# A change to a kernel

A Trainium2 kernel in raw Bass. Each change is traced through the code before it is run; then its result is given, and at the end why.

## The inputs

From the reference program:

~~~python
D_MODEL = 1024
BATCH = 1
SEQ = 256
DEPTH = 1
HEAD_DIM = 64
DSWA_PATTERNS = ((128, 1), (512, 4), (2048, 16))
DSWA_HEADS_PER_GROUP = 4
DSWA_GROUPS = len(DSWA_PATTERNS)
DSWA_HEADS = DSWA_GROUPS * DSWA_HEADS_PER_GROUP
FOX_HEADS = 8
ATTN_BLOCK = 128
NUM_BUCKETS = 32
MAX_DISTANCE = 2048
N_EXPERTS = 32
TOP_K = 4
D_FF_EXPERT = D_MODEL
SWIGLU_LIMIT = 7.0
SWIGLU_ALPHA = 1.702
EXPERT_BLOCK = 256
RMS_EPS = 1e-6
NEG_INF = -1e30
DSWA_WIDTH = DSWA_HEADS * HEAD_DIM
DSWA_OUT_WIDTH = DSWA_HEADS_PER_GROUP * HEAD_DIM
FOX_WIDTH = FOX_HEADS * HEAD_DIM
IN_PROJ_WIDTH = 3 * DSWA_WIDTH + 3 * FOX_WIDTH + FOX_HEADS + 2 * D_MODEL
kernel_name = "hybrid_dilated_fox_moe_layer"
_drawn_inputs = setup_inputs
def setup_inputs(seed: int = 0) -> dict:
    key = jax.random.key(seed)
    ks = jax.random.split(key, 20)
    f32 = jnp.float32
    nrm = lambda k, shape, s: jax.random.normal(k, shape, f32) * s
    return {
        "x": nrm(ks[0], (BATCH, SEQ, D_MODEL), 1.0),
        "ln1_g": 1.0 + nrm(ks[1], (DEPTH, D_MODEL), 0.02),
        "w_in": nrm(ks[2], (DEPTH, D_MODEL, IN_PROJ_WIDTH), D_MODEL ** -0.5),
        "b_forget": jnp.linspace(1.0, 6.0, FOX_HEADS, dtype=f32)[None, :] + nrm(ks[3], (DEPTH, FOX_HEADS), 0.1),
        "b_gate": nrm(ks[4], (DEPTH, 2 * D_MODEL), 0.1),
        "q_norm_a": 1.0 + nrm(ks[5], (DEPTH, HEAD_DIM), 0.02),
        "k_norm_a": 1.0 + nrm(ks[6], (DEPTH, HEAD_DIM), 0.02),
        "q_norm_b": 1.0 + nrm(ks[7], (DEPTH, HEAD_DIM), 0.02),
        "k_norm_b": 1.0 + nrm(ks[8], (DEPTH, HEAD_DIM), 0.02),
        "rel_bias": nrm(ks[9], (NUM_BUCKETS, DSWA_HEADS), 0.5),
        "w_branch_a": nrm(ks[10], (DEPTH, DSWA_OUT_WIDTH, D_MODEL), DSWA_OUT_WIDTH ** -0.5),
        "w_branch_b": nrm(ks[11], (DEPTH, FOX_WIDTH, D_MODEL), FOX_WIDTH ** -0.5),
        "w_out": nrm(ks[12], (DEPTH, D_MODEL, D_MODEL), D_MODEL ** -0.5),
        "ln2_g": 1.0 + nrm(ks[13], (DEPTH, D_MODEL), 0.02),
        "w_router": nrm(ks[14], (DEPTH, D_MODEL, N_EXPERTS), D_MODEL ** -0.5),
        "b_router": nrm(ks[15], (DEPTH, N_EXPERTS), 0.01),
        "w_gate_up": nrm(ks[16], (DEPTH, N_EXPERTS, D_MODEL, 2 * D_FF_EXPERT), D_MODEL ** -0.5),
        "b_gate_up": nrm(ks[17], (DEPTH, N_EXPERTS, 2 * D_FF_EXPERT), 0.01),
        "w_down": nrm(ks[18], (DEPTH, N_EXPERTS, D_FF_EXPERT, D_MODEL), D_FF_EXPERT ** -0.5),
        "b_down": nrm(ks[19], (DEPTH, N_EXPERTS, D_MODEL), 0.01),
    }
def setup_inputs(seed=0):
    import zlib
    import numpy as np
    out = dict(_drawn_inputs(seed))
    spreads = {}
    factors = {'ln1_g': 2.784,
     'b_gate': 2.881,
     'q_norm_a': 6.904,
     'k_norm_a': 4.896,
     'q_norm_b': 7.674,
     'k_norm_b': 3.592,
     'b_gate_up': 23.79,
     'b_down': 27.471,
     'ln2_g': 2.683,
     'b_router': 4.064}
    for name, (base, spread) in spreads.items():
        noise = np.random.default_rng([zlib.crc32(name.encode()), seed]).standard_normal(out[name].shape)
        drawn = base * np.exp(spread * noise) if base else spread * noise
        out[name] = __import__('jax').numpy.asarray(drawn.astype(out[name].dtype))
    for name, factor in factors.items():
        out[name] = (out[name] * factor).astype(out[name].dtype)
    return out
~~~

## The kernel

This version passes the check below. Parts that the changes do not touch are left out, as marked.

~~~python
from contextlib import ExitStack
import numpy as np
import concourse.bass as bass
from concourse import mybir
F32 = mybir.dt.float32
F32R = mybir.dt.float32r
I32 = mybir.dt.int32
U32 = mybir.dt.uint32
ALU = mybir.AluOpType
ACT = mybir.ActivationFunctionType
AX_X = mybir.AxisListType.X
P = 128
D = 1024
SEQ = 256
TT = SEQ // P
KB = D // P
HD = 64
GROUPS, SLOTHEADS = 3, 4
AH = GROUPS * SLOTHEADS
AW = AH * HD
FH = 8
FW = FH * HD
EPS = 1e-6
NEG = -1e30
NB = 32
NE = 32
TOPK = 4
LIMIT, ALPHA = 7.0, 1.702
SLOTS = 64
MAXPASS = SEQ // SLOTS
BIG = 10000.0
RING = 6
LEAD = 20
EXTRA = 3
PAIR = 3
SLOT = 4096
BANK = 512
QKW = 2 * AW + 2 * FW
VW = AW + FW
IN_CHUNKS = [
    (0, 512, [(0, 512, "qk", 0)]),
    (512, 512, [(0, 512, "qk", 512)]),
    (1024, 512, [(0, 512, "qk", 1024)]),
    (2048, 512, [(0, 256, "v", 512), (256, 256, "qk", 1536)]),
    (2560, 512, [(0, 512, "qk", 1792)]),
    (3072, 512, [(0, 256, "qk", 2304), (256, 256, "v", 768)]),
    (3584, 264, [(0, 256, "v", 1024), (256, 8, "f", 0)]),
    (1536, 512, [(0, 512, "v", 0)]),
    (3848, 512, [(0, 512, "g", 0)]),
    (4360, 512, [(0, 512, "g", 512)]),
    (4872, 512, [(0, 512, "g", 1024)]),
    (5384, 512, [(0, 512, "g", 1536)]),
]
NQK = 6
NIN = len(IN_CHUNKS)
NSMALL = 14
GATE0 = 8
QK_BATCHES = [(0, 4, 0), (4, 2, 0), (6, 4, 1), (10, 2, 1), (12, 4, 2), (16, 4, 3)]
FLIP_AT = 2
TOEP = 2 * P + P
PAIRS = ([("a", t, s) for t in range(TT) for s in (0, 2)]
         + [("b", t, s) for t in range(TT) for s in (0, 2, 4, 6)])
NPAIR = len(PAIRS)
NPA = 2 * TT
NU = 2 * NPAIR
NUA = 2 * NPA
def keys(p):
    return (PAIRS[p][1] + 1) * P
def width(p):
    return keys(p) * (GROUPS if PAIRS[p][0] == "a" else 1)
def blocks(p):
    kind, t, _ = PAIRS[p]
    return [(i, g, k) for i in range(2) for g in range(GROUPS if kind == "a" else 1) for k in range(t + 1)]
PIECES = [(p, blocks(p)[n:n + 4]) for p in range(NPAIR) for n in range(0, len(blocks(p)), 4)]
NGB = 2 * D // P
PER_GB = 3 * KB
FILLS = NGB * PER_GB
LATE = 24
SPLIT_POOL = 9
def attention_order():
    order, filled = [], 0
    def fill(count):
        nonlocal filled
        for n in range(min(count, FILLS - LATE - filled)):
            if n and filled % (2 * PER_GB) == 0:
                break
            order.append(("fill", filled))
            filled += 1
# ... lines 89 to 109 left out
ATTENTION = attention_order()
def build(nc, a, out):
    with ExitStack() as ctx:
        def sb(name, shape, dt=F32):
            return ctx.enter_context(nc.sbuf_tensor(name, shape, dt))
        def sem(name):
            return ctx.enter_context(nc.semaphore(name))
        def sb_split(name, n):
            t = sb(name, [P, n])
            return t, nc.alloc_sbuf_tensor_at(name + "_r", [P, n], F32R, offset=nc.sbuf_base - 4 * n)
        pairs_of = [sb_split(f"ring{i}", SLOT) for i in range(RING)]
        ring = [x[0] for x in pairs_of]
        ring_r = [x[1] for x in pairs_of]
        ps = [ctx.enter_context(nc.psum_tensor(f"ps{i}", [P, 2 * BANK], F32)) for i in range(4)]
        def bank(i):
            return ps[i // 2][:, (i % 2) * BANK:(i % 2 + 1) * BANK]
        xres_f, hT_lo_f = sb_split("xres", TT * D)
        xres = xres_f[:, :].rearrange("p (t d) -> p t d", t=TT)
        reg_n = sb("reg_n", [P, TT * D])
        reg_t, hT_hi_f = sb_split("reg_t", KB * SEQ)
        reg_a = sb("reg_a", [P, TT * QKW])
        reg_b = sb("reg_b", [P, TT * QKW])
        vals = sb("vals", [P, TT, VW])
        gates = sb("gates", [P, NGB, SEQ])
        reg_r = sb("reg_r", [P, AH * SEQ])
        slots = [r[:, :] for r in ring]
        slots += [reg_b[:, 0:SLOT], gates[:, :, :].rearrange("p j s -> p (j s)"), reg_a[:, 0:SLOT]]
        h = reg_n[:, :].rearrange("p (t d) -> p t d", t=TT)
        oflat = reg_n[:, :]
        o_a = oflat[:, 0:TT * SLOTHEADS * HD].rearrange("p (t d) -> p t d", t=TT)
        o_b = oflat[:, TT * SLOTHEADS * HD:TT * (SLOTHEADS * HD + FW)].rearrange("p (t d) -> p t d", t=TT)
        hn = h
        hT = xres_f[:, :].rearrange("p (k s) -> p k s", k=KB)
        hT_hi = hT_hi_f[:, :].rearrange("p (k s) -> p k s", k=KB)
        hT_lo = hT_lo_f[:, :].rearrange("p (k s) -> p k s", k=KB)
        qk = reg_a[:, :].rearrange("p (t d) -> p t d", t=TT)
        sq = reg_b[:, 2048:2048 + TT * BANK].rearrange("p (t d) -> p t d", t=TT)
        qkT = reg_b[:, :].rearrange("p (k s) -> p k s", k=QKW // P)
        mT = reg_n[:, :].rearrange("p (k s) -> p k s", k=KB)
        junk = reg_t[:, :].rearrange("p (t d) -> p t d", t=TT)
        bgu = reg_r[:, 0:2 * D]
        bdown = reg_r[:, 2 * D:3 * D]
        toep = reg_r[:, :].rearrange("p (h c) -> p h c", h=AH)
        prod = reg_a[:, 0:4 * SEQ].rearrange("p (i b s) -> p i b s", i=2, b=2)
        onehot = reg_b[0:NB, 0:TOEP]
        rmask = reg_b[0:AH, TOEP:2 * TOEP]
# ... lines 156 to 158 left out
        hw = TT * TOPK * NE
        oT = vflat[:, 0:6 * SEQ].rearrange("p (k s) -> p k s", k=6)
        x1T = vflat[:, 512:512 + KB * SEQ].rearrange("p (k s) -> p k s", k=KB)
        hit = vflat[:, 0:hw].rearrange("p (t k e) -> p t k e", t=TT, k=TOPK)
        ghit = vflat[:, hw:2 * hw].rearrange("p (t k e) -> p t k e", t=TT, k=TOPK)
        GT = vflat[0:NE, 2 * hw:2 * hw + SEQ]
        logits, mask, G, posm = (vflat[:, 3 * hw + i * TT * NE:3 * hw + (i + 1) * TT * NE]
                                 .rearrange("p (t e) -> p t e", t=TT) for i in range(4))
        at = [0]
        def take(n):
            at[0] += n
            assert at[0] <= TT * QKW
            return reg_a[:, at[0] - n:at[0]]
# ... lines 172 to 182 left out
        table = reg_b[:, SLOT + 264:SLOT + 264 + 5 * (MAXPASS * NE + 1)].rearrange("p (e c) -> p e c", c=5)
        zeros = h[:, 0, 0:SEQ]
        ident = sb("ident", [P, P])
        anti = sb("anti", [P, P])
        ones = sb("ones", [P, P])
        tri_le = sb("tri_le", [P, P])
        tri_lt = sb("tri_lt", [P, P])
        causal = sb("causal", [P, SEQ])
        iota_i = sb("iota_i", [P, P], I32)
        slot_no = sb("slot_no", [P, P])
        exp_i = sb("exp_i", [P, NE], I32)
        exp_no = sb("exp_no", [P, NE])
        thr_i = sb("thr_i", [P, MAXPASS - 1], I32)
        thr = sb("thr", [P, MAXPASS - 1])
        g1 = sb("g1", [P, KB])
        g2 = sb("g2", [P, KB])
        brow = sb("brow", [NGB + KB, P])
        bcol = sb("bcol", [P, NGB + KB])
        gain = sb("gain", [P, 4])
        fbias = sb("fbias", [P, FH])
        rbias = sb("rbias", [P, NE])
        wr = sb("wr", [P, KB, NE])
        stat = sb("stat", [P, 4, TT])
        ssq = sb("ssq", [P, TT, 2])
        qstat = sb("qstat", [P, 2, TT, QKW // HD])
        fz = sb("fz", [P, TT, FH])
        fw = sb("fw", [P, 3, TT, FH])
        logf = sb("logf", [P, TT, FH])
        cum = sb("cum", [P, TT, FH])
        negcT = sb("negcT", [FH, SEQ])
        amax = sb("amax", [P, NU])
        nmax = sb("nmax", [P, NU])
        den = sb("den", [P, NU])
        rden = sb("rden", [P, NU])
        top = sb("top", [P, TT, 8])
        topi = sb("topi", [P, TT, 8], U32)
        topf = sb("topf", [P, TT, TOPK])
        ntop = sb("ntop", [P, TT])
        egate = sb("egate", [P, TT, TOPK])
        esum = sb("esum", [P, TT])
        ersum = sb("ersum", [P, TT])
        cmax = sb("cmax", [P, 1])
        over = sb("over", [P, MAXPASS - 1])
        more = sb("more", [P, 1])
        counts = sb("counts", [P, 5], I32)
        scratch = nc.dram_tensor("rel_rows", [AH * TOEP], F32, kind="Internal")
        landed = [sem(f"landed{i}") for i in range(RING + EXTRA)]
        landed_half = sem("landed_half")
        used = sem("used")
        x_in = [sem(f"x_in{t}") for t in range(TT)]
        w0_tail = sem("w0_tail")
        g1_in, rel_op_in, small_in = sem("g1_in"), sem("rel_op_in"), sem("small_in")
        ebias_in, x2_in = sem("ebias_in"), sem("x2_in")
        consts = sem("consts")
        sq1, var1, std1, rstd1, h_ok, hT_ps, hT_raw = (sem(n) for n in (
            "sq1", "var1", "std1", "rstd1", "h_ok", "hT_ps", "hT_raw"))
        hT_hi_ok, hT_lo_ok = sem("hT_hi_ok"), sem("hT_lo_ok")
        w_hi, w_lo, pool_hi, pool_lo = sem("w_hi"), sem("w_lo"), sem("pool_hi"), sem("pool_lo")
        flip_ps, flip_ok = sem("flip_ps"), sem("flip_ok")
        gain_ok, rel_ps, rel_ok, rel_out, rel_in = (sem(n) for n in ("gain_ok", "rel_ps", "rel_ok", "rel_out", "rel_in"))
        proj, ev_act, ev_dve = sem("proj"), sem("ev_act"), sem("ev_dve")
        gate_ps, gate_raw, gate_ok = sem("gate_ps"), sem("gate_raw"), sem("gate_ok")
        bcol_ps, bcol_ok = sem("bcol_ps"), sem("bcol_ok")
        qsq, qsum, qvar, qstd, qrstd, qn = (sem(n) for n in ("qsq", "qsum", "qvar", "qstd", "qrstd", "qn"))
        qT_ps, qT_ok = sem("qT_ps"), sem("qT_ok")
        fstep, fexp, fln, logf_ok, cum_ps, cum_ok = (sem(n) for n in (
            "fstep", "fexp", "fln", "logf_ok", "cum_ps", "cum_ok"))
        sc_ps, sc_add, mx, nmx, pr_ok = (sem(n) for n in ("sc_ps", "sc_add", "mx", "nmx", "pr_ok"))
        pT_ps, pT_ok, pv, rden_ok, o_ok = (sem(n) for n in ("pT_ps", "pT_ok", "pv", "rden_ok", "o_ok"))
        oT_ps, oT_act, oT_dve, br_ps, br_mul = (sem(n) for n in ("oT_ps", "oT_act", "oT_dve", "br_ps", "br_mul"))
        mT_ok, wo_ps, x1_ok = sem("mT_ok"), sem("wo_ps"), sem("x1_ok")
        sq2, norm2, std2, hn_ok, x1T_ps, x1T_act, x1T_dve = (sem(n) for n in (
            "sq2", "norm2", "std2", "hn_ok", "x1T_ps", "x1T_act", "x1T_dve"))
        lg_ps, lg_ok, tops, topm, gexp2, rt, mask_ok = (sem(n) for n in (
            "lg_ps", "lg_ok", "tops", "topm", "gexp2", "rt", "mask_ok"))
        tot_ps = sem("tot_ps")
        pos_ps, GT_ps, GT_ok, tab_ok, cnt_ok = (sem(n) for n in ("pos_ps", "GT_ps", "GT_ok", "tab_ok", "cnt_ok"))
        zero_ok, wr_ok = sem("zero_ok"), sem("wr_ok")
        col_ok, pick_ok, gpick_ok, xg_ps, xg_ok, gp_ps, gp_ok = (sem(n) for n in (
            "col_ok", "pick_ok", "gpick_ok", "xg_ps", "xg_ok", "gp_ps", "gp_ok"))
        gu_ps, g_ok, sig_ok, u_ok, ug_ok, mid_ok, midT_ps, midT_ok = (sem(n) for n in (
            "gu_ps", "g_ok", "sig_ok", "u_ok", "ug_ok", "mid_ok", "midT_ps", "midT_ok"))
        dn_ps, yb_ok = sem("dn_ps"), sem("yb_ok")
        scat = [sem(f"scat{i}") for i in range(2 * TT)]
        fin, stored = sem("fin"), sem("stored")
        n_pre = NIN + 4
        def home(n):
            if n < NIN:
                return 2 * (n % PAIR), 16 * (n // PAIR + 1)
            s = n - NIN
            return s, (0 if s % 2 else 16 * (NIN // PAIR)) + (32 if s == 0 else 16)
        def rounded(n):
            return 2 * (n % PAIR) + 1
        pre_land = [max([home(n)[1] for n in range(n_pre) if home(n)[0] == s], default=0) for s in range(RING)]
        pre_land += [0] * EXTRA
        def in_chunk_read(eng, n):
            if n < GATE0:
                eng.wait_ge(proj, 2 * (n + 1))
            else:
                eng.wait_ge(gate_ps, 2 * (n - GATE0 + 1))
        def chunk_of(slot, n):
            w = IN_CHUNKS[n][1]
            return slot[:, 0:KB * w].rearrange("p (k c) -> p k c", k=KB)
        PER = 6
        def eslot(c, odd):
            return RING + c if odd and c < EXTRA else (n_pre + c) % RING
# ... lines 289 to 307 left out
        def eland(c):
            return 32 if c < 4 else 16
        block = ctx.enter_context(nc.Block())
        @block.sync
        def _(sp):
# ... lines 313 to 326 left out
            for n, (c0, w, _) in enumerate(IN_CHUNKS):
# ... lines 328 to 336 left out
                if n == PAIR:
                    sp.wait_ge(rel_ok, 1)
                    sp.dma_start(scratch.ap().rearrange("(h c) -> h c", h=AH), rrow).then_inc(rel_out, 16)
                    sp.wait_ge(rel_out, 16)
                    sp.dma_start(toep, bass.AP(scratch, 0, [[1, P], [TOEP, AH], [1, SEQ]])).then_inc(rel_in, 16)
            wbr = [(NIN, 0, a["w_branch_a"][0], 0, 2), (NIN, 2, a["w_branch_b"][0], 0, 2),
                   (NIN + 1, 0, a["w_branch_b"][0], 2, 2), (NIN + 2, 0, a["w_out"][0], 0, 4),
# ... lines 344 to 365 left out
            def load_first(t, e, odd):
                sp.wait_ge(used, t * 3 - 5)
                expert_load(sp, e, 0, odd)
                sp.wait_ge(gu_ps, t * 2 - 3)
                expert_load(sp, e, 1, odd)
                sp.wait_ge(used, t * 3 - 4)
                expert_load(sp, e, 2, odd)
            def load_last(t, e):
                sp.wait_ge(gu_ps, t * 2)
                expert_load(sp, e, 3, False)
                sp.wait_ge(used, t * 3)
                expert_load(sp, e, 4, False)
                sp.wait_ge(dn_ps, t)
                expert_load(sp, e, 5, False)
# ... lines 380 to 405 left out
        def _(pool):
            pool.memset(ones[:, :], 1.0).then_inc(consts, 1)
            pool.memset(zeros, 0.0).then_inc(consts, 1)
            pool.wait_ge(consts, 2)
# ... lines 410 to 415 left out
            pool.affine_select(out=causal[:, :], in_=zeros, compare_op=ALU.is_ge, fill=NEG, base=P,
                               pattern=[[-1, SEQ]], channel_multiplier=1).then_inc(consts, 1)
            pool.iota(iota_i[:, :], pattern=[[0, 2], [1, SLOTS]], base=0, channel_multiplier=0).then_inc(consts, 1)
            pool.iota(exp_i[:, :], pattern=[[1, NE]], base=0, channel_multiplier=0).then_inc(consts, 1)
# ... lines 420 to 426 left out
            for c in range(NQK):
                s0, w, _, d0 = [x for x in IN_CHUNKS[c][2] if x[2] == "qk"][0]
                for t in range(TT):
# ... lines 430 to 432 left out
                    q = qk[:, t, d0:d0 + w]
                    pool.tensor_tensor(sq[:, t, 0:w], q, q, ALU.mult).then_inc(qsq, 1)
            for c in range(SPLIT_POOL, NIN):
                s, count = home(c)
# ... lines 437 to 440 left out
                pool.tensor_tensor(chunk_of(ring_r[s], c), chunk_of(ring[s], c), chunk_of(ring_r[rounded(c)], c),
                                   ALU.subtract).then_inc(pool_lo, 1)
            for j in range(KB):
                pool.wait_ge(br_mul, j + 1)
# ... lines 445 to 470 left out
        def _(act):
# ... lines 472 to 487 left out
            def round_chunk(c):
                if c >= SPLIT_POOL:
                    return
                if c >= PAIR:
                    in_chunk_read(act, c - PAIR)
                s, count = home(c)
                act.wait_ge(landed[s], count)
                ks = slice(0, KB // 2 if c == 0 else KB)
                act.activation(chunk_of(ring_r[rounded(c)], c)[:, ks, :], chunk_of(ring[s], c)[:, ks, :],
                               ACT.Copy).then_inc(w_hi, 1)
# ... lines 498 to 512 left out
            def gates_out(i):
                act.wait_ge(gate_ps, i + 1)
                for j in (2 * i, 2 * i + 1):
                    last = act.activation(gates[:, j, :], bank(5)[:, (j % 2) * SEQ:(j % 2 + 1) * SEQ], ACT.Identity,
                                          bias=bcol[:, j:j + 1])
                last.then_inc(gate_raw, 1)
            act.wait_ge(bcol_ok, 1)
            gates_out(0)
            act.wait_ge(fstep, 2)
            act.activation(fw[:, 1, :, :], fw[:, 0, :, :], ACT.Exp).then_inc(fexp, 1)
            act.wait_ge(fstep, 3)
            act.activation(fw[:, 2, :, :], fw[:, 1, :, :], ACT.Ln).then_inc(fln, 1)
            for what, n in ATTENTION:
                if what == "soft":
# ... lines 527 to 573 left out
            act.wait_ge(GT_ps, 1)
            act.activation(GT, bank(6)[0:NE, 0:SEQ], ACT.Copy).then_inc(GT_ok, 1)
            def expert_step(t, last):
                for j in range(2):
# ... lines 578 to 596 left out
        def _(dve):
            dve.wait_ge(sq1, TT)
            dve.tensor_scalar(stat[:, 1, :], stat[:, 0, :], 1.0 / D, EPS, ALU.mult, ALU.add).then_inc(var1, 1)
            dve.wait_ge(std1, 1)
            dve.reciprocal(stat[:, 3, :], stat[:, 2, :]).then_inc(rstd1, 1)
            dve.wait_ge(rstd1, 1)
            for t in range(TT):
                dve.wait_ge(consts, 13)
                dve.tensor_scalar(h[:, t, :], xres[:, t, :], stat[:, 3, t:t + 1], None, ALU.mult).then_inc(h_ok, 1)
            dve.wait_ge(g1_in, 16)
            dve.wait_ge(h_ok, TT)
            for i in range(4):
                t, half = i // 2, i % 2
                dve.wait_ge(hT_ps, i + 1)
                dve.tensor_tensor(hT[:, 4 * half:4 * half + 4, t * P:(t + 1) * P],
                                  bank(i).rearrange("p (k s) -> p k s", k=4),
                                  g1[:, 4 * half:4 * half + 4].unsqueeze(2).to_broadcast([P, 4, P]),
                                  ALU.mult).then_inc(hT_raw, 1)
            dve.wait_ge(landed[home(0)[0]], home(0)[1])
            ks = slice(KB // 2, KB)
            dve.tensor_copy(chunk_of(ring_r[rounded(0)], 0)[:, ks, :], chunk_of(ring[home(0)[0]], 0)[:, ks, :]).then_inc(
                w0_tail, 1)
            for i in range(4):
                t, half = i // 2, i % 2
                dve.wait_ge(hT_hi_ok, i + 1)
                q = (slice(None), slice(4 * half, 4 * half + 4), slice(t * P, (t + 1) * P))
                dve.tensor_tensor(hT_lo[q], hT[q], hT_hi[q], ALU.subtract).then_inc(hT_lo_ok, 1)
            def rest_of_chunk(c):
                if c >= SPLIT_POOL:
                    return
                s = home(c)[0]
                dve.wait_ge(w_hi, c + 1)
                if c == 0:
                    dve.wait_ge(w0_tail, 1)
                dve.tensor_tensor(chunk_of(ring_r[s], c), chunk_of(ring[s], c), chunk_of(ring_r[rounded(c)], c),
                                  ALU.subtract).then_inc(w_lo, 1)
            rest_of_chunk(0)
            rest_of_chunk(1)
            dve.wait_ge(rel_ps, 1)
            dve.tensor_tensor(rrow, bank(4)[0:AH, 0:TOEP], rmask, ALU.add).then_inc(rel_ok, 1)
            for c in range(GATE0):
# ... lines 638 to 643 left out
                if c == 1:
# ... lines 645 to 647 left out
                    dve.wait_ge(bcol_ok, 1)
                    dve.tensor_tensor(wr[:, :, :], wr[:, :, :], bcol[:, NGB:NGB + KB].unsqueeze(2).to_broadcast([P, KB, NE]),
                                      ALU.mult).then_inc(wr_ok, 1)
                    for i in (0, 2):
                        dve.tensor_scalar(gain[:, i:i + 1], gain[:, i:i + 1], HD ** -0.5, None, ALU.mult).then_inc(gain_ok, 1)
                if 1 <= c <= NQK:
                    s0, w, _, d0 = [x for x in IN_CHUNKS[c - 1][2] if x[2] == "qk"][0]
                    for t in range(TT):
                        dve.wait_ge(qsq, TT * (c - 1) + t + 1)
# ... lines 657 to 659 left out
                if c == NQK:
                    dve.wait_ge(qsum, TT * NQK)
                    dve.tensor_scalar(qstat[:, 0, :, :], qstat[:, 0, :, :], 1.0 / HD, EPS, ALU.mult,
                                      ALU.add).then_inc(qvar, 1)
            dve.wait_ge(qstd, 1)
            dve.reciprocal(qstat[:, 0, :, :], qstat[:, 1, :, :]).then_inc(qrstd, 1)
            dve.wait_ge(qrstd, 1)
            dve.wait_ge(gain_ok, 2)
            for i in range(len(QK_BATCHES) * TT):
                t, (b0, nb, gi) = i // len(QK_BATCHES), QK_BATCHES[i % len(QK_BATCHES)]
                if i % len(QK_BATCHES) == 0:
                    q = qk[:, t, :].rearrange("p (h d) -> p h d", d=HD)
                    dve.tensor_tensor(q, q, qstat[:, 0, t, :].unsqueeze(2).to_broadcast([P, QKW // HD, HD]),
                                      ALU.mult).then_inc(qn, 1)
                dve.wait_ge(qT_ps, i + 1)
                dve.tensor_scalar(qkT[:, b0:b0 + nb, t * P:(t + 1) * P],
                                  bank(i % 4)[:, 0:nb * P].rearrange("p (k s) -> p k s", k=nb),
                                  gain[:, gi:gi + 1], None, ALU.mult).then_inc(qT_ok, 1)
                if i == len(QK_BATCHES):
                    dve.wait_ge(ev_act, GATE0)
                    dve.wait_ge(ev_dve, GATE0)
                    dve.tensor_tensor(fz[:, :, :], fz[:, :, :], fbias[:, :].unsqueeze(1).to_broadcast([P, TT, FH]),
                                      ALU.add).then_inc(fstep, 1)
                    dve.wait_ge(fstep, 1)
                    dve.scalar_tensor_tensor(out=fw[:, 0, :, :], in0=fz[:, :, :], scalar=-1.0, in1=fz[:, :, :],
                                             op0=ALU.mult, op1=ALU.min).then_inc(fstep, 1)
                if i == len(QK_BATCHES) + 2:
                    dve.wait_ge(fexp, 1)
                    dve.tensor_scalar(fw[:, 1, :, :], fw[:, 1, :, :], 1.0, None, ALU.add).then_inc(fstep, 1)
            dve.wait_ge(fln, 1)
            dve.scalar_tensor_tensor(out=logf[:, :, :], in0=fz[:, :, :], scalar=0.0, in1=fw[:, 2, :, :], op0=ALU.min,
                                     op1=ALU.subtract).then_inc(logf_ok, 1)
            dve.wait_ge(consts, 13)
            def attn_out(n, u0, u1, src, dst):
                dve.wait_ge(pr_ok, u1)
                dve.reciprocal(rden[:, u0:u1], den[:, u0:u1]).then_inc(rden_ok, 1)
                dve.wait_ge(rden_ok, n)
                dve.wait_ge(pv, 1 + max(i for i, (p, _) in enumerate(PIECES) if 2 * p < u1))
                dve.tensor_tensor(dst.rearrange("p (u d) -> p u d", d=HD), src.rearrange("p (u d) -> p u d", d=HD),
                                  rden[:, u0:u1].unsqueeze(2).to_broadcast([P, u1 - u0, HD]), ALU.mult).then_inc(o_ok, 1)
            for what, p in ATTENTION:
                if what != "scores":
                    continue
                kind, t, s0 = PAIRS[p]
                nk = keys(p)
                dve.wait_ge(sc_ps, p + 1)
                if p >= 2:
                    dve.wait_ge(pT_ps, 1 + max(i for i, (v, _) in enumerate(PIECES) if v == p - 2))
                if p == 0:
                    dve.wait_ge(flip_ok, AH // 2)
                if p == NPA:
                    dve.wait_ge(cum_ok, 2)
                for i in range(2):
                    if kind == "a":
                        dve.tensor_tensor(probs[p % 2][:, i, 0:3 * nk].rearrange("p (g c) -> p g c", g=3),
                                          ps[i][:, 0:3 * SEQ].rearrange("p (g c) -> p g c", g=3)[:, :, 0:nk],
                                          toep[:, :, :].rearrange("p (g s) c -> p g s c", g=3)[:, :, s0 + i, SEQ - nk:SEQ],
                                          ALU.add).then_inc(sc_add, 1)
                    else:
                        dve.scalar_tensor_tensor(out=probs[p % 2][:, i, 0:nk], in0=bank(2 * i + p % 2)[:, 0:nk],
                                                 scalar=cum[:, t, s0 + i:s0 + i + 1], in1=causal[:, SEQ - nk:SEQ],
                                                 op0=ALU.add, op1=ALU.add).then_inc(sc_add, 1)
                dve.wait_ge(sc_add, 2 * p + 2)
                dve.tensor_reduce(amax[:, 2 * p:2 * p + 2], probs[p % 2][:, :, 0:width(p)], AX_X, ALU.max).then_inc(mx, 1)
                dve.wait_ge(mx, p + 1)
                dve.tensor_scalar(nmax[:, 2 * p:2 * p + 2], amax[:, 2 * p:2 * p + 2], -1.0, None, ALU.mult).then_inc(nmx, 1)
                if p == 0:
                    dve.wait_ge(cum_ps, 1)
                    dve.tensor_copy(cum[:, :, :], bank(6)[:, 0:TT * FH].rearrange("p (t h) -> p t h", t=TT)).then_inc(cum_ok, 1)
                    dve.tensor_scalar(negcT[:, :], bank(7)[0:FH, 0:SEQ], -1.0, None, ALU.mult).then_inc(cum_ok, 1)
                if p == NPA + 1:
                    attn_out(1, 0, NUA, bank(6), o_a.rearrange("p t d -> p (t d)"))
                if p == NPA + FH // 2 + 1:
                    attn_out(2, NUA, NUA + FH, bank(7), o_b[:, 0, :])
            attn_out(3, NUA + FH, NU, bank(6), o_b[:, 1, :])
            dve.memset(bgu[:, :], 0.0).then_inc(zero_ok, 1)
            dve.wait_ge(oT_ps, 2)
            dve.tensor_copy(oT[:, :, P:SEQ], ps[1][:, 0:6 * P].rearrange("p (k s) -> p k s", k=6)).then_inc(oT_dve, 1)
            for j in range(KB):
                dve.wait_ge(br_ps, j + 1)
                dve.wait_ge(gate_ok, j + 1)
                if j >= 2:
                    dve.wait_ge(mT_ok, j - 1)
                dve.tensor_tensor(prod[:, j % 2, :, :], bank(4 + j % 4).rearrange("p (b s) -> p b s", b=2),
                                  gates[:, :, :].rearrange("p (b j) s -> p j b s", b=2)[:, j, :, :],
                                  ALU.mult).then_inc(br_mul, 1)
            dve.wait_ge(x2_in, 16 * TT)
            for i in range(2 * TT):
                t, n = i // 2, i % 2
# ... lines 749 to 757 left out
            dve.wait_ge(norm2, 1)
            dve.tensor_scalar(stat[:, 1, :], stat[:, 0, :], 1.0 / D, EPS, ALU.mult, ALU.add).then_inc(norm2, 1)
            dve.wait_ge(std2, 1)
            dve.reciprocal(stat[:, 3, :], stat[:, 2, :]).then_inc(norm2, 1)
# ... lines 762 to 771 left out
            for t in range(TT):
                dve.max_index(topi[:, t, :], top[:, t, :], logits[:, t, :]).then_inc(tops, 1)
            dve.tensor_scalar(ntop[:, :], top[:, :, 0], -1.0, None, ALU.mult).then_inc(topm, 1)
            dve.wait_ge(tops, 2 * TT)
            dve.tensor_copy(topf[:, :, :], topi[:, :, 0:TOPK]).then_inc(rt, 1)
            dve.wait_ge(rt, 1)
            hs = [P, TT, TOPK, NE]
            dve.tensor_tensor(hit, exp_no[:, :].unsqueeze(1).unsqueeze(1).to_broadcast(hs),
                              topf[:, :, :].unsqueeze(3).to_broadcast(hs), ALU.is_equal).then_inc(rt, 1)
            dve.wait_ge(rt, 2)
            dve.tensor_reduce(mask[:, :, :], hit.rearrange("p t k e -> p t e k"), AX_X,
# ... lines 783 to 786 left out
            dve.tensor_tensor(egate[:, :, :], egate[:, :, :], ersum[:, :].unsqueeze(2).to_broadcast([P, TT, TOPK]),
                              ALU.mult).then_inc(rt, 1)
            dve.wait_ge(rt, 4)
            dve.tensor_tensor(ghit, hit, egate[:, :, :].unsqueeze(3).to_broadcast(hs),
                              ALU.mult).then_inc(rt, 1)
            dve.wait_ge(rt, 5)
            dve.tensor_reduce(G[:, :, :], ghit.rearrange("p t k e -> p t e k"), AX_X,
# ... lines 794 to 799 left out
            for q in range(MAXPASS):
                rows = table[:, q * NE:(q + 1) * NE, :].rearrange("p e c -> p c e")
                dve.tensor_scalar(rows[:, 0:TT, :], posm[:, :, :], BIG - SLOTS * q, None, ALU.add)
                dve.tensor_copy(rows[:, TT:2 * TT, :], G[:, :, :])
                dve.tensor_copy(rows[:, 2 * TT, :], ident[:, 0:NE]).then_inc(tab_ok, 1)
            dve.memset(table[:, MAXPASS * NE, :], BIG).then_inc(tab_ok, 1)
            dve.wait_ge(tot_ps, 1)
            dve.tensor_reduce(cmax[:, :], bank(5)[:, 0:NE], AX_X, ALU.max).then_inc(cnt_ok, 1)
            dve.wait_ge(cnt_ok, 1)
            dve.tensor_scalar(over[:, :], thr[:, :], cmax[:, 0:1], None, ALU.is_lt).then_inc(rt, 1)
            dve.wait_ge(rt, 8)
            dve.tensor_reduce(more[:, :], over[:, :], AX_X, ALU.add).then_inc(rt, 1)
            dve.wait_ge(rt, 9)
            dve.tensor_scalar(counts[:, 0:1], more[:, :], float(NE), NE - 1.0, ALU.mult, ALU.add).then_inc(cnt_ok, 1)
            dve.tensor_scalar(counts[:, 4:5], more[:, :], float(NE), float(NE), ALU.mult, ALU.add).then_inc(cnt_ok, 1)
            dve.tensor_scalar(counts[:, 1:2], more[:, :], 1.0, None, ALU.add).then_inc(cnt_ok, 1)
            dve.tensor_scalar(counts[:, 2:3], more[:, :], NE / 2, NE / 2, ALU.mult, ALU.add).then_inc(cnt_ok, 1)
            dve.tensor_scalar(counts[:, 3:4], more[:, :], NE / 2, NE / 2 - 1, ALU.mult, ALU.add).then_inc(cnt_ok, 1)
            def gathered(t):
                dve.wait_ge(xg_ps, t + 1)
                dve.tensor_tensor(xT, bank(4).rearrange("p (k s) -> p k s", k=KB),
                                  g2[:, :].unsqueeze(2).to_broadcast([P, KB, SLOTS]), ALU.mult).then_inc(xg_ok, 1)
            dve.wait_ge(cnt_ok, 6)
            last_step = dve.value_load(counts[0:1, 0:1], min_val=NE - 1, max_val=MAXPASS * NE - 1)
            gathered(0)
            def activations(t):
                for j in range(2):
                    dve.wait_ge(gu_ps, 2 * t + j + 1)
                    if j:
                        dve.wait_ge(mid_ok, 2 * t + 1)
                    dve.tensor_scalar(glu_g, bank(4 + j)[:, 0:2 * P], LIMIT, None, ALU.min).then_inc(g_ok, 1)
                    dve.tensor_scalar(glu_u, bank(4 + j)[:, 2 * P:4 * P], LIMIT, -LIMIT, ALU.min, ALU.max).then_inc(u_ok, 1)
                    dve.wait_ge(u_ok, 2 * t + j + 1)
                    dve.wait_ge(g_ok, 2 * t + j + 1)
                    dve.scalar_tensor_tensor(out=glu_u, in0=glu_u, scalar=1.0, in1=glu_g, op0=ALU.add,
                                             op1=ALU.mult).then_inc(ug_ok, 1)
                    dve.wait_ge(ug_ok, 2 * t + j + 1)
                    dve.wait_ge(sig_ok, 2 * t + j + 1)
                    if j:
                        dve.wait_ge(midT_ps, 2 * t + 1)
                    dve.tensor_tensor(mid, glu_u, glu_s, ALU.mult).then_inc(mid_ok, 1)
            with dve.Fori(0, last_step) as t:
                activations(t)
# ... lines 843 to 850 left out
        def _(pe):
            dma_done = lambda n: pe.wait_ge(landed[home(n)[0]], home(n)[1])
            def keep_warm(n):
                for _ in range(n):
                    pe.matmul(bank(6)[:, 0:P], ident[:, :], ones[:, :], start=True, stop=True)
# ... lines 856 to 864 left out
            def turn_rows():
                pe.wait_ge(small_in, 16 * NSMALL)
                pe.transpose(bank(5)[:, 0:NGB + KB], brow[:, :], ident[0:NGB + KB, 0:NGB + KB]).then_inc(bcol_ps, 1)
            def split_done(c, i):
                if c >= SPLIT_POOL:
                    if i == 0:
                        pe.wait_ge(pool_lo, c - SPLIT_POOL + 1)
                elif i == 0:
                    pe.wait_ge(w_hi, c + 1)
                    if c == 0:
                        pe.wait_ge(w0_tail, 1)
                elif i == 2:
                    pe.wait_ge(w_lo, c + 1)
                if c == 0 and i == 1:
                    pe.wait_ge(hT_lo_ok, 4)
            def operands(c, i):
                x = hT_lo if i == 1 else hT_hi
                return x, chunk_of(ring_r[home(c)[0] if i == 2 else rounded(c)], c)
# ... lines 883 to 912 left out
            for c in range(GATE0):
                project(c)
                if c == 0:
                    pe.wait_ge(rel_op_in, 48)
                    pe.matmul(bank(4)[0:AH, 0:TOEP], rel, onehot, start=True, stop=True).then_inc(rel_ps, 1)
                if c == FLIP_AT - 1:
                    turn_rows()
                if c == FLIP_AT:
# ... lines 921 to 923 left out
                    for i in range(AH // 2):
                        if i >= 4:
                            pe.wait_ge(flip_ok, i - 3)
                        pe.matmul(bank(4 + i % 4), anti[:, :], reg_r[:, i * BANK:(i + 1) * BANK], start=True,
                                  stop=True).then_inc(flip_ps, 1)
            pe.wait_ge(flip_ok, AH // 2)
            for i in range(len(QK_BATCHES) * TT):
                t, (b0, nb, _) = i // len(QK_BATCHES), QK_BATCHES[i % len(QK_BATCHES)]
                if i % len(QK_BATCHES) == 0:
                    for n in range(t * 2 * PER_GB, (t + 1) * 2 * PER_GB):
                        fill(n)
                pe.wait_ge(qn, t + 1)
                if i >= 4:
                    pe.wait_ge(qT_ok, i - 3)
                for k in range(nb):
                    last = pe.transpose(bank(i % 4)[:, k * P:(k + 1) * P], qk[:, t, (b0 + k) * P:(b0 + k + 1) * P],
                                        ident[:, :])
                last.then_inc(qT_ps, 1)
            def cumulate():
                pe.wait_ge(logf_ok, 1)
                pe.wait_ge(consts, 13)
                pe.matmul(bank(6)[:, 0:FH], tri_le[:, :], logf[:, 0, :], start=True, stop=True)
                pe.matmul(bank(6)[:, FH:2 * FH], ones[:, :], logf[:, 0, :], start=True, stop=False)
                pe.matmul(bank(6)[:, FH:2 * FH], tri_le[:, :], logf[:, 1, :], start=False, stop=True)
                pe.matmul(bank(7)[0:FH, 0:P], logf[:, 0, :], tri_le[:, :], start=True, stop=True)
                pe.matmul(bank(7)[0:FH, P:SEQ], logf[:, 0, :], ones[:, :], start=True, stop=False)
                pe.matmul(bank(7)[0:FH, P:SEQ], logf[:, 1, :], tri_le[:, :], start=False, stop=True).then_inc(cum_ps, 1)
            def scores(p):
                kind, t, s0 = PAIRS[p]
                nk = keys(p)
                if p:
                    pe.wait_ge(sc_add, 2 * (p if p <= NPA else p - 1))
                out = [ps[i][:, :] if kind == "a" else bank(2 * i + p % 2) for i in range(2)]
                if kind == "b":
                    for i in range(2):
                        pe.matmul(out[i][:, 0:nk], ident[0:FH, s0 + i:s0 + i + 1].to_broadcast([FH, P]), negcT[:, 0:nk],
                                  start=True, stop=False)
                for g in range(GROUPS if kind == "a" else 1):
                    for i in range(2):
                        hd = g * SLOTHEADS + s0 + i if kind == "a" else s0 + i
                        qb, kb = (hd // 2, AH // 2 + hd // 2) if kind == "a" else (AH + hd // 2, AH + FH // 2 + hd // 2)
                        last = pe.matmul(out[i][:, g * SEQ:g * SEQ + nk], qkT[i * HD:(i + 1) * HD, qb, t * P:(t + 1) * P],
                                         qkT[i * HD:(i + 1) * HD, kb, 0:nk], start=(kind == "a"), stop=True)
                last.then_inc(sc_ps, 1)
            def turn(n):
                p, bs = PIECES[n]
                pe.wait_ge(pr_ok, 2 * p + 2)
                if n:
                    pe.wait_ge(pT_ok, n)
                for m, (i, g, k) in enumerate(bs):
                    o = g * keys(p) + k * P
                    last = pe.transpose(bank(4)[:, m * P:(m + 1) * P], probs[p % 2][:, i, o:o + P], ident[:, :])
                last.then_inc(pT_ps, 1)
            def values(n):
                p, bs = PIECES[n]
                kind, t, s0 = PAIRS[p]
                pe.wait_ge(pT_ok, n + 1)
                if p == NPA + FH // 2:
                    pe.wait_ge(o_ok, 1)
                ob = bank(6) if kind == "a" or t == 1 else bank(7)
                for m, (i, g, k) in enumerate(bs):
                    o = (t * SLOTHEADS + s0 + i if kind == "a" else s0 + i) * HD
                    v0 = (g * SLOTHEADS + s0 + i) * HD if kind == "a" else AW + (s0 + i) * HD
                    last = pe.matmul(ob[:, o:o + HD], probsT[n % 4][:, m * P:(m + 1) * P], vals[:, k, v0:v0 + HD],
                                     start=((i, g, k) == (i, 0, 0)),
                                     stop=(k == t and g == (GROUPS - 1 if kind == "a" else 0)))
                last.then_inc(pv, 1)
            keep_warm(9)
            pe.wait_ge(qT_ok, len(QK_BATCHES) * TT)
            for what, n in ATTENTION:
# ... lines 994 to 999 left out
                if (what, n) == ("values", 0):
                    pe.wait_ge(cum_ok, 2)
                if what == "turn":
                    turn(n)
# ... lines 1004 to 1029 left out
            def turn_x1(i):
                t, half = i // 2, i % 2
                pe.wait_ge(x1_ok, i + 1)
                for k in range(4):
                    b = 4 * half + k
                    last = pe.transpose(bank(4 + i)[:, k * P:(k + 1) * P], xres[:, t, b * P:(b + 1) * P], ident[:, :])
                last.then_inc(x1T_ps, 1)
            def route(t):
                if t == 0:
                    pe.wait_ge(wr_ok, 1)
                for k in range(KB):
                    if k % 4 == 0:
                        pe.wait_ge((x1T_act, x1T_dve)[k // 4], t + 1)
                    last = pe.matmul(bank(0)[:, t * NE:(t + 1) * NE], x1T[:, k, t * P:(t + 1) * P], wr[:, k, :],
                                     start=(k == 0), stop=(k == KB - 1))
                last.then_inc(lg_ps, 1)
# ... lines 1046 to 1066 left out
            pe.matmul(bank(4)[:, NE:2 * NE], ones[:, :], mask[:, 0, :], start=True, stop=False)
            pe.matmul(bank(4)[:, NE:2 * NE], tri_lt[:, :], mask[:, 1, :], start=False, stop=True).then_inc(pos_ps, 1)
            pe.matmul(bank(5)[:, 0:NE], ones[:, :], mask[:, 0, :], start=True, stop=False)
            pe.matmul(bank(5)[:, 0:NE], ones[:, :], mask[:, 1, :], start=False, stop=True).then_inc(tot_ps, 1)
            keep_warm(9)
            def add_biases():
                pe.wait_ge(GT_ok, 1)
                for t in range(TT):
                    for n in range(2):
                        pe.matmul(bank(2 * t + n), GT[:, t * P:(t + 1) * P], bdown[0:NE, n * BANK:(n + 1) * BANK],
                                  start=False, stop=False, skip_group_check=True)
            def gather(t):
                pe.wait_ge(pick_ok, t + 1)
                for k in range(KB):
                    for tt in range(TT):
                        last = pe.matmul(bank(4)[:, k * SLOTS:(k + 1) * SLOTS],
                                         hn[:, tt, :].rearrange("p (q k) -> p k q", k=KB)[:, k, :], pick[:, tt, :],
                                         start=(tt == 0), stop=(tt == TT - 1))
                last.then_inc(xg_ps, 1)
            def turn_gates(t):
                pe.wait_ge(gpick_ok, t + 1)
                for tt in range(TT):
                    last = pe.transpose(bank(7)[:, tt * P:(tt + 1) * P], gpick[:, tt, :], ident[:, :])
                last.then_inc(gp_ps, 1)
            def turn_mid(t, j):
                pe.wait_ge(mid_ok, t * 2 + (j + 1))
                if j:
                    pe.wait_ge(midT_ok, t * 2 + 1)
                for b in range(2):
                    last = pe.transpose(bank(7)[:, (2 * j + b) * P:(2 * j + b + 1) * P], mid[:, b * P:(b + 1) * P],
                                        ident[:, :])
                last.then_inc(midT_ps, 1)
            def chunk(i, u, c):
                s = eslot(c, u == 1)
                uses = i + 1 if c < EXTRA else i * 2 + (u + 1)
                pe.wait_ge(landed[s], uses * eland(c) + pre_land[s])
# ... lines 1103 to 1125 left out
            last.then_inc(GT_ps, 1)
            def step_pair(i, first=False, last=False):
                for u in range(2):
                    t = i * 2 + u
# ... lines 1130 to 1163 left out
                    for tt in range(TT):
                        for n in range(2):
                            pe.matmul(bank(2 * tt + n), gpickT[n * SLOTS:(n + 1) * SLOTS, tt * P:(tt + 1) * P],
                                      yb[n * SLOTS:(n + 1) * SLOTS, :], start=(first and u == 0), stop=False,
                                      skip_group_check=True).then_inc(scat[2 * tt + n], 1)
            step_pair(0, first=True)
            pe.wait_ge(cnt_ok, 6)
# ... lines 1171 to 1187 left out
_INS = ["x", "ln1_g", "w_in", "b_forget", "b_gate", "q_norm_a", "k_norm_a", "q_norm_b", "k_norm_b", "rel_bias",
        "w_branch_a", "w_branch_b", "w_out", "ln2_g", "w_router", "b_router", "w_gate_up", "b_gate_up", "w_down",
        "b_down"]
def kernel(**inputs):
# ... lines 1192 to 1199 left out
    for name, v in given.items():
        arrays[f"in_{name}"] = v
        args[name] = nc.dram_tensor(f"in_{name}", v.shape, _mybir.dt.from_np(v.dtype), kind="ExternalInput").ap()
    out = nc.dram_tensor("out_0", (1, SEQ, D), F32, kind="ExternalOutput").ap()
# ... lines 1204 to 1207 left out
~~~

## The check

Each version is built for the chip and then run in the instruction-level simulator with its race detector on. The run must end, and the outputs must be finite and agree with the reference within bounds. A version can fail by a data race, a semaphore race, a deadlock, NaN or inf, wrong values, a read of memory that it has not written, or a refusal by the build. The simulator fills memory that was never written with NaN and refuses most reads of bytes that still belong to an earlier tile.

## Change 1, to the kernel above

~~~diff
--- before.py
+++ after.py
@@ -57,6 +57,7 @@
 GATE0 = 8
 QK_BATCHES = [(0, 4, 0), (4, 2, 0), (6, 4, 1), (10, 2, 1), (12, 4, 2), (16, 4, 3)]
 FLIP_AT = 2
+LO = 32
 TOEP = 2 * P + P
 PAIRS = ([("a", t, s) for t in range(TT) for s in (0, 2)]
          + [("b", t, s) for t in range(TT) for s in (0, 2, 4, 6)])
@@ -125,7 +126,7 @@
             return ps[i // 2][:, (i % 2) * BANK:(i % 2 + 1) * BANK]
         xres_f, hT_lo_f = sb_split("xres", TT * D)
         xres = xres_f[:, :].rearrange("p (t d) -> p t d", t=TT)
-        reg_n = sb("reg_n", [P, TT * D])
+        reg_n, reg_n_r = sb_split("reg_n", TT * D)
         reg_t, hT_hi_f = sb_split("reg_t", KB * SEQ)
         reg_a = sb("reg_a", [P, TT * QKW])
         reg_b = sb("reg_b", [P, TT * QKW])
@@ -207,9 +208,11 @@
         qstat = sb("qstat", [P, 2, TT, QKW // HD])
         fz = sb("fz", [P, TT, FH])
         fw = sb("fw", [P, 3, TT, FH])
-        logf = sb("logf", [P, TT, FH])
         cum = sb("cum", [P, TT, FH])
-        negcT = sb("negcT", [FH, SEQ])
+        negcT = sb("negcT", [LO + FH, SEQ])
+        ck = reg_n_r[0:LO + FH, 1536:1536 + SEQ]
+        ck_sel = reg_n_r[0:LO + FH, 1792:1792 + FH]
+        logf = reg_n[:, 1800:1800 + TT * (LO + FH)].rearrange("p (t h) -> p t h", t=TT)
         amax = sb("amax", [P, NU])
         nmax = sb("nmax", [P, NU])
         den = sb("den", [P, NU])
@@ -247,6 +250,7 @@
         qT_ps, qT_ok = sem("qT_ps"), sem("qT_ok")
         fstep, fexp, fln, logf_ok, cum_ps, cum_ok = (sem(n) for n in (
             "fstep", "fexp", "fln", "logf_ok", "cum_ps", "cum_ok"))
+        ck_ok = sem("ck_ok")
         sc_ps, sc_add, mx, nmx, pr_ok = (sem(n) for n in ("sc_ps", "sc_add", "mx", "nmx", "pr_ok"))
         pT_ps, pT_ok, pv, rden_ok, o_ok = (sem(n) for n in ("pT_ps", "pT_ok", "pv", "rden_ok", "o_ok"))
         oT_ps, oT_act, oT_dve, br_ps, br_mul = (sem(n) for n in ("oT_ps", "oT_act", "oT_dve", "br_ps", "br_mul"))
@@ -675,6 +679,11 @@
                 dve.tensor_scalar(qkT[:, b0:b0 + nb, t * P:(t + 1) * P],
                                   bank(i % 4)[:, 0:nb * P].rearrange("p (k s) -> p k s", k=nb),
                                   gain[:, gi:gi + 1], None, ALU.mult).then_inc(qT_ok, 1)
+                if i == 0:
+                    dve.memset(logf[:, :, :], 0.0).then_inc(logf_ok, 1)
+                    for c in (0, LO):
+                        n = LO if c == 0 else FH
+                        dve.tensor_copy(ck_sel[c:c + n, :], ident[c:c + n, c:c + FH])
                 if i == len(QK_BATCHES):
                     dve.wait_ge(ev_act, GATE0)
                     dve.wait_ge(ev_dve, GATE0)
@@ -687,8 +696,10 @@
                     dve.wait_ge(fexp, 1)
                     dve.tensor_scalar(fw[:, 1, :, :], fw[:, 1, :, :], 1.0, None, ALU.add).then_inc(fstep, 1)
             dve.wait_ge(fln, 1)
-            dve.scalar_tensor_tensor(out=logf[:, :, :], in0=fz[:, :, :], scalar=0.0, in1=fw[:, 2, :, :], op0=ALU.min,
-                                     op1=ALU.subtract).then_inc(logf_ok, 1)
+            dve.wait_ge(logf_ok, 1)
+            for c in (0, LO):
+                dve.scalar_tensor_tensor(out=logf[:, :, c:c + FH], in0=fz[:, :, :], scalar=0.0, in1=fw[:, 2, :, :],
+                                         op0=ALU.min, op1=ALU.subtract).then_inc(logf_ok, 1)
             dve.wait_ge(consts, 13)
             def attn_out(n, u0, u1, src, dst):
                 dve.wait_ge(pr_ok, u1)
@@ -726,7 +737,11 @@
                 if p == 0:
                     dve.wait_ge(cum_ps, 1)
                     dve.tensor_copy(cum[:, :, :], bank(6)[:, 0:TT * FH].rearrange("p (t h) -> p t h", t=TT)).then_inc(cum_ok, 1)
-                    dve.tensor_scalar(negcT[:, :], bank(7)[0:FH, 0:SEQ], -1.0, None, ALU.mult).then_inc(cum_ok, 1)
+                    dve.tensor_scalar(negcT[:, :], bank(7)[0:LO + FH, 0:SEQ], -1.0, None, ALU.mult).then_inc(cum_ok, 1)
+                    dve.wait_ge(cum_ok, 2)
+                    dve.tensor_copy(ck, negcT[:, :]).then_inc(ck_ok, 1)
+                    dve.wait_ge(ck_ok, 1)
+                    dve.tensor_tensor(ck[LO:LO + FH, :], negcT[LO:LO + FH, :], ck[LO:LO + FH, :], ALU.subtract).then_inc(ck_ok, 1)
                 if p == NPA + 1:
                     attn_out(1, 0, NUA, bank(6), o_a.rearrange("p t d -> p (t d)"))
                 if p == NPA + FH // 2 + 1:
@@ -940,14 +955,14 @@
                                         ident[:, :])
                 last.then_inc(qT_ps, 1)
             def cumulate():
-                pe.wait_ge(logf_ok, 1)
+                pe.wait_ge(logf_ok, 3)
                 pe.wait_ge(consts, 13)
-                pe.matmul(bank(6)[:, 0:FH], tri_le[:, :], logf[:, 0, :], start=True, stop=True)
-                pe.matmul(bank(6)[:, FH:2 * FH], ones[:, :], logf[:, 0, :], start=True, stop=False)
-                pe.matmul(bank(6)[:, FH:2 * FH], tri_le[:, :], logf[:, 1, :], start=False, stop=True)
-                pe.matmul(bank(7)[0:FH, 0:P], logf[:, 0, :], tri_le[:, :], start=True, stop=True)
-                pe.matmul(bank(7)[0:FH, P:SEQ], logf[:, 0, :], ones[:, :], start=True, stop=False)
-                pe.matmul(bank(7)[0:FH, P:SEQ], logf[:, 1, :], tri_le[:, :], start=False, stop=True).then_inc(cum_ps, 1)
+                pe.matmul(bank(6)[:, 0:FH], tri_le[:, :], logf[:, 0, 0:FH], start=True, stop=True)
+                pe.matmul(bank(6)[:, FH:2 * FH], ones[:, :], logf[:, 0, 0:FH], start=True, stop=False)
+                pe.matmul(bank(6)[:, FH:2 * FH], tri_le[:, :], logf[:, 1, 0:FH], start=False, stop=True)
+                pe.matmul(bank(7)[0:LO + FH, 0:P], logf[:, 0, :], tri_le[:, :], start=True, stop=True)
+                pe.matmul(bank(7)[0:LO + FH, P:SEQ], logf[:, 0, :], ones[:, :], start=True, stop=False)
+                pe.matmul(bank(7)[0:LO + FH, P:SEQ], logf[:, 1, :], tri_le[:, :], start=False, stop=True).then_inc(cum_ps, 1)
             def scores(p):
                 kind, t, s0 = PAIRS[p]
                 nk = keys(p)
@@ -955,8 +970,10 @@
                     pe.wait_ge(sc_add, 2 * (p if p <= NPA else p - 1))
                 out = [ps[i][:, :] if kind == "a" else bank(2 * i + p % 2) for i in range(2)]
                 if kind == "b":
+                    if p == NPA:
+                        pe.wait_ge(ck_ok, 2)
                     for i in range(2):
-                        pe.matmul(out[i][:, 0:nk], ident[0:FH, s0 + i:s0 + i + 1].to_broadcast([FH, P]), negcT[:, 0:nk],
+                        pe.matmul(out[i][:, 0:nk], ck_sel[:, s0 + i:s0 + i + 1].to_broadcast([LO + FH, P]), ck[:, 0:nk],
                                   start=True, stop=False)
                 for g in range(GROUPS if kind == "a" else 1):
                     for i in range(2):
~~~

### Trace

1. The diff, hunk by hunk.
 - `LO = 32` is a new constant.
 - `reg_n` becomes `sb_split("reg_n", TT * D)`, which adds the F32R alias `reg_n_r`.
 - `logf` leaves its own tensor and becomes `reg_n` columns 1800 to 1879, shaped [128, 2, 40]. `negcT` grows to 40 partitions. `ck` is `reg_n_r[0:40, 1536:1792]`, and `ck_sel` is `reg_n_r[0:40, 1792:1800]`.
 - A new semaphore `ck_ok` appears.
 - In the DVE's `qT` loop, at `i == 0`: a memset of `logf` (`logf_ok` +1) and two copies of `ident` into `ck_sel`.
 - The `logf` computation is done twice, at columns 0 and 32, after `wait_ge(logf_ok, 1)`.
 - At `p == 0`: `negcT` from 40 PSUM rows, then the copy into `ck` and the low-part subtract, both on `ck_ok`.
 - `cumulate` waits for `logf_ok` 3 and writes bank 7 rows 0 to 39.
 - `scores` waits for `ck_ok` 2 at `p == NPA`; the bias matmul uses `ck_sel` and `ck`.

2. Space and the alias. `sb_split` places the alias at `nc.sbuf_base - 4 * n`, here 8192 bytes back, exactly the tensor just allocated. The dedicated `logf` (64 bytes per partition) disappears and `negcT` keeps its 1024 bytes per partition, so space falls slightly.

3. Do the new columns of `reg_n` overlap live data? `o_a` spans 0 to 511, since 2·4·64 = 512. `o_b` runs from 512 to 2·(256+512) = 1536. The new pieces are 1536–1791, 1792–1799 and 1800–1879, all below 2048 and mutually disjoint. `zeros` is `h[:, 0, 0:256]`, columns 0 to 255.
 The earlier tenant of 1536–1879 is `h[:, 1, 512:856]`. Its consumer is the transpose stage counted by `hT_ps`, and the DVE waited for `hT_ps` up to 4 before `hT_raw`, far ahead of the memset at `i == 0`. The DVE's own writes to `h` were waited on through `h_ok`. The definitions of `probs` and `probsT` are left out, so their placement cannot be read; the printed aliases of `reg_n` (`h`, `o_a`, `o_b`, `mT`, `zeros`, `hn`) leave the range free.

4. Later tenants: `mT` and `hn` reuse all of `reg_n`. The Pool loop at `for j in range(KB)` waits `br_mul` j+1, which the DVE raises after `br_ps`. PE raises `br_ps` behind the attention matmuls, and the Trainium skill states that matmuls start and complete in program order. The reads of `ck` are finished by then.

5. `ck_sel` contents. For c = 0, n = 32: `ck_sel[0:32, :]` takes `ident[0:32, 0:8]`, ones at (h, h), zeros in rows 8 to 31. For c = 32, n = 8: `ck_sel[32:40, :]` takes `ident[32:40, 32:40]`, ones at (32+h, h). Column h thus selects rows h and 32+h. All 40 rows are written. `ident` is ready, because the DVE already waited `consts` 13.

6. Neither `ck_sel` copy increments a semaphore. Can PE read it early? PE waits `ck_ok` 2, raised by a DVE instruction much later in the same queue. The skill calls the VectorE queue strict FIFO and says the next instruction normally drains its predecessor. The warning against relying on that drain concerns nearby reads on the same engine. Between these copies and the final subtract stand many DVE instructions, with waits on PE's results (`qT_ps`, `sc_ps`, `cum_ps`) and on the DVE's own counts. The table code, where two uncounted writes precede `tab_ok`, uses the same chaining with much less distance.

7. `logf` counting. The memset gives 1; the DVE waits 1 before overwriting parts of it, so that write order is explicit. The two `scalar_tensor_tensor` give 2 and 3. They write columns 0–7 and 32–39 of each t; columns 8–31 stay 0. Only the DVE increments, and PE waits for 3, the total. No partial count can satisfy PE.

8. `cumulate` shapes. `logf[:, 0, :]` is [128, 40] stationary and `tri_le` [128, 128] moving, giving [40, 128] in `bank(7)[0:40, 0:128]`. Columns 128–255 receive `ones` then `tri_le` on tile 1. Rows 0–7 and 32–39 hold identical sums, rows 8–31 hold zero.
 With M = 40 the zero region is quadrants 0 and 1 of bank 7. The second `start=True` clears bits of columns 0–127 too, but that group is finished and receives no further accumulation. Bank 6 takes `logf[..., 0:FH]` with its former shape. The bank 7 attention outputs come later, behind PE's `cum_ok` 2 wait at `("values", 0)`.

9. DVE chain at `p == 0`. After `cum_ps` 1, `cum` raises `cum_ok` to 1 and `negcT` to 2. `wait_ge(cum_ok, 2)` precedes the copy, which fills all 40 rows of `ck` with rounded values and raises `ck_ok` to 1. After that wait, the subtract computes `negcT[32:40] - ck[32:40]` in place, raising 2. Both inputs start at partition 32, the same quadrant, so the skill's hang condition on mismatched quadrants does not apply. The in-place pattern matches element for element.

10. Values. Rows 0–7 are the rounded part, rows 32–39 the residue. The selector adds both, so the bias regains nearly full precision; rows 8–31 contribute a finite zero times zero. Broadcasting the selector column to 128 columns gives every query the same -cum[key], as before.

11. Scores trips. At `p = 4` (first "b", t = 0, nk = 128) PE waits `ck_ok` 2 once. A middle trip, `p = 8` (t = 1, nk = 256), and the last, `p = 11` with s0 = 6, use selector columns 0, 1 and 6, 7, inside the eight. Could this wait close a cycle? The DVE raises `ck_ok` in its `p == 0` turn, behind its waits for `sc_ps`, `flip_ok` and `cum_ps`. `scores(4)` already needs `sc_add` 8, so the DVE must pass `p == 0` anyway. The call site of `cumulate` is left out, but its former dependency on `cum_ps` is unchanged.

12. Operand legality. Both bias operands are F32R and both, like the ring splits, were written under F32R; here DVE wrote them. K = 40 starts at partition 0. nk is 128 or 256, within one bank. The subsequent F32 score matmul accumulates into the same fp32 PSUM words, with bits set by the bias. The unsettled point is the zero-step F32R stationary operand, sometimes starting at an odd column (4-byte aligned); the Trainium skill asks only element alignment and states no ban on it.

13. Weighing. Space, ordering, counts, quadrants and values all close. The riskiest new access is PE's read of `ck` and `ck_sel`, closed by `pe.wait_ge(ck_ok, 2)`. The remaining doubt is a builder refusal of the broadcast F32R weight, or an unseen tenant of `reg_n`. The forecast is a pass.

Verdict before the run: it passes the check (chance of passing: 80 in 100).

### Result

The version failed with a data race.

~~~text
PsumBankConflict: PSUM bank conflict (core 0): PE WRITE(ps1) and the earlier PE WRITE(ps1) both use PSUM bank 2, partitions 0-31, and nothing orders them: the earlier instruction is PE instruction #763 and engine PE is only synchronized with PE instructions through #739. PSUM collision: two Tensor Engine matmuls from different row tiles (stationary operands at SBUF partitions 0 and 64, tiling mode 64x128) write the same PSUM bank quadrant (partitions 0-127 and 0-127) without ordering. The PE array runs different row tiles of one tiling mode concurrently; on trn2 this is NRT error 1004 (PSUM_COLLISION) at 4 or more fp32 columns per matmul and silently wrong sums at 1-2 columns.
Prior Instruction I-2505 :  PE Matmult out=[dt.float32@ps1_set:[[1024, 128], [1, 128]]] in=[dt.float32r@reg_n_r_56_set+1536:[[2048, 40], [1, 128]], dt.float32r@reg_n_r_56_set+1793:[[2048, 40], [0, 128]]] start_tensor_calc=True stop_tensor_calc=False tile_size=(64, 128) tile_position=(0, 0) 
Current Instruction I-2507 :  PE Matmult out=[dt.float32@ps1_set:[[1024, 128], [1, 128]]] in=[dt.float32@reg_b_set+331776:[[5120, 64], [1, 128]], dt.float32@reg_b_set+330752:[[5120, 64], [1, 128]]] start_tensor_calc=False stop_tensor_calc=True tile_size=(64, 128) tile_position=(64, 0)  update:S[sc_ps]++1
~~~

## Trying a fix

In `scores`, the bias matmul for `i = 1` (I-2505) writes `ps1` from `ck_sel` and `ck`, partitions 0 to 39. Its 40 rows need a row tile of 64, so it runs as tile_size (64, 128), position (0, 0). The score matmul I-2507 adds into the same bank 2 from `qkT` partitions 64 to 127: also tiling mode 64x128, position (64, 0). Different row tiles of one mode may run together, and no wait separates the two. The old bias matmul had `FH` = 8 rows and so another mode. `LO = 32`, making `LO + FH` 40, set the fault off. The repair tried here moves the bias out of mode 64x128. `LO = 64` gives 72 rows, hence the 128-row array, in every place that uses `LO`; two 8-row matmuls at partitions 0 and 32 would repeat the collision.

~~~diff
--- before.py
+++ after.py
@@ -58,5 +58,5 @@
 QK_BATCHES = [(0, 4, 0), (4, 2, 0), (6, 4, 1), (10, 2, 1), (12, 4, 2), (16, 4, 3)]
 FLIP_AT = 2
-LO = 32
+LO = 64
 TOEP = 2 * P + P
 PAIRS = ([("a", t, s) for t in range(TT) for s in (0, 2)]
~~~

With 72 rows the bias matmul takes all four row groups, so it is no longer a separate row tile in the mode of the scores. `logf` grows to 144 columns, 1800 to 1943, below 2048; `ck` and `ck_sel` keep their columns. The copies and the subtract start at partitions 0 or 64, and rows 8 to 63 stay zero. Remaining risks are an unprinted tenant of the added `reg_n` columns or a mixed-mode ordering rule. A pass is likely. Chance of passing: 88 in 100.

The patched version passed the check.

The run confirms that the collision no longer stops the check; it prints no tile size for the 72 rows, and the patched version was not run on a chip. By the message's rule the patch cures the fault: the bias leaves tiling mode 64x128, and no wait is added. The whole change is kept. It takes 64 more columns of `reg_n` for `logf`, 1880 to 1943; some aliases are defined in left-out lines, so that these columns are free rests on the run and not on the printed code. The printed lines show no other place to mend.

## Why change 1 failed

The rule comes from the message, and the PSUM page of the Trainium skill agrees: different row tiles of one tiling mode must not write one bank and quadrant unordered.

Before the change the same bank was also written from partition 0 and then from 64. What likely protected it is that the short contraction took a smaller row tile, hence another tiling mode, which is not printed.

A chip can be harmed: the PSUM page measured error 1004 at four or more fp32 columns, and this writes 128.

The trace in hindsight. Step 12 went wrong. It checked "K = 40 starts at partition 0" and one bank per output, then let the score matmul accumulate "into the same fp32 PSUM words", assuming queue order separates the two writes. It never asked which row tile each occupies. The code showed it: 40 rows exceed 32 and fit a 64-row tile, while `HD = 64` puts the second head's operands in the other one. The TensorE page of the Trainium skill says row tiles run concurrently. Step 4's quoted program order for matmuls does not cover that case.

Step 11 walked these very trips but followed the waits and the selector columns, not the start partitions. Step 13 repeated the error: it counted ordering as closed and placed the remaining doubt in a builder refusal or an unseen tenant of `reg_n`.

Step 6 leaned partly on distance and on similar uncounted writes in the table code, which alone prove nothing. Its conclusion is not shown false: the message does not fault the `ck_sel` copies, and the patched version passes with them still uncounted.

To carry over. When a change sets the contraction rows or the start partition of a matmul whose output shares a PSUM bank and quadrant with another matmul's output, in the same columns or not, work out each one's row tile and tiling mode. Two different row tiles of one mode writing one bank and quadrant need ordering beyond the queue, or a change of tile, mode or bank so that they no longer meet, as in the patch here.
